# A change to a kernel

A Trainium2 kernel in Tile for eight cores. Each change is traced through the code before it is run; then its result is given, and at the end why.

## The inputs

From the reference program:

~~~python
D_MODEL = 1024
BATCH = 1
SEQ = 512
DEPTH = 2
HEAD_DIM = 64
NSA_HEADS = 8
NSA_KV_HEADS = 2
NSA_WIDTH = NSA_HEADS * HEAD_DIM
NSA_KV_WIDTH = NSA_KV_HEADS * HEAD_DIM
CMP_BLOCK = 32
CMP_STRIDE = 16
CMP_HIDDEN = 256
SEL_BLOCK = 64
SEL_TOPK = 16
WINDOW = 512
NSA_Q_BLOCK = 64
DIFF_HEADS = 4
DIFF_QK_WIDTH = 2 * DIFF_HEADS * HEAD_DIM
DIFF_V_WIDTH = DIFF_HEADS * 2 * HEAD_DIM
DIFF_Q_BLOCK = 128
D_FF = -(-8 * D_MODEL // (3 * 256)) * 256
ROPE_THETA = 500000.0
ROPE_FRACTION = 4
ALPHA = (2 * DEPTH) ** 0.25
BETA = (8 * DEPTH) ** -0.25
EPS = 1e-5
NEG_INF = -1e30
FORCE_SCORE = 1e9
IN_SIZES = (NSA_WIDTH, NSA_KV_WIDTH, NSA_KV_WIDTH, NSA_KV_WIDTH, NSA_KV_WIDTH,
            NSA_KV_WIDTH, NSA_KV_WIDTH, NSA_HEADS * 3,
            DIFF_QK_WIDTH, DIFF_QK_WIDTH, DIFF_V_WIDTH, 2 * D_MODEL)
IN_COLS = sum(IN_SIZES)
kernel_name = "hybrid_nsa_diffattn_deepnorm_adaln"
_drawn_inputs = setup_float32
def setup_float32(seed: int = 0) -> dict:
    key = jax.random.key(0)
    ks = jax.random.split(key, 24)
    nrm = lambda k, shape, s: jax.random.normal(k, shape, jnp.float32) * s
    L = DEPTH
    return {
        "x": nrm(ks[0], (BATCH, SEQ, D_MODEL), 1.0),
        "c": nrm(ks[1], (BATCH, D_MODEL), 1.0),
        "w_ada": nrm(ks[2], (L, D_MODEL, 6 * D_MODEL), 0.1 * D_MODEL ** -0.5),
        "b_ada": nrm(ks[3], (L, 6 * D_MODEL), 0.01),
        "w_in": nrm(ks[4], (L, D_MODEL, IN_COLS), D_MODEL ** -0.5),
        "cmp_pe_k": nrm(ks[5], (L, CMP_BLOCK, HEAD_DIM), 0.1),
        "cmp_w1_k": nrm(ks[6], (L, CMP_BLOCK * HEAD_DIM, CMP_HIDDEN), (CMP_BLOCK * HEAD_DIM) ** -0.5),
        "cmp_w2_k": nrm(ks[7], (L, CMP_HIDDEN, HEAD_DIM), CMP_HIDDEN ** -0.5),
        "cmp_pe_v": nrm(ks[8], (L, CMP_BLOCK, HEAD_DIM), 0.1),
        "cmp_w1_v": nrm(ks[9], (L, CMP_BLOCK * HEAD_DIM, CMP_HIDDEN), (CMP_BLOCK * HEAD_DIM) ** -0.5),
        "cmp_w2_v": nrm(ks[10], (L, CMP_HIDDEN, HEAD_DIM), CMP_HIDDEN ** -0.5),
        "diff_lambda": nrm(ks[11], (L, 4, HEAD_DIM), 0.1),
        "diff_norm_g": 1.0 + nrm(ks[12], (L, 2 * HEAD_DIM), 0.02),
        "w_branch_nsa": nrm(ks[13], (L, NSA_WIDTH, D_MODEL), BETA * NSA_WIDTH ** -0.5),
        "w_branch_diff": nrm(ks[14], (L, DIFF_V_WIDTH, D_MODEL), BETA * DIFF_V_WIDTH ** -0.5),
        "w_out": nrm(ks[15], (L, D_MODEL, D_MODEL), BETA * D_MODEL ** -0.5),
        "ln1_g": 1.0 + nrm(ks[16], (L, D_MODEL), 0.02),
        "ln1_b": nrm(ks[17], (L, D_MODEL), 0.01),
        "w_ffn_in": nrm(ks[18], (L, D_MODEL, 2 * D_FF), D_MODEL ** -0.5),
        "w_ffn_out": nrm(ks[19], (L, D_FF, D_MODEL), BETA * D_FF ** -0.5),
        "ln2_g": 1.0 + nrm(ks[20], (L, D_MODEL), 0.02),
        "ln2_b": nrm(ks[21], (L, D_MODEL), 0.01),
    }
def setup_float32(seed=0):
    import zlib
    import numpy as np
    out = dict(_drawn_inputs(seed))
    spreads = {}
    factors = {'b_ada': 5.884,
     'cmp_pe_k': 8.0,
     'cmp_w1_k': 8.0,
     'cmp_w2_k': 7.938,
     'cmp_pe_v': 8.0,
     'cmp_w1_v': 3.2,
     'diff_lambda': 4.672,
     'diff_norm_g': 28.269,
     'ln1_b': 3.658,
     'ln2_b': 3.727}
    for name, (base, spread) in spreads.items():
        noise = np.random.default_rng([zlib.crc32(name.encode()), seed]).standard_normal(out[name].shape)
        drawn = base * np.exp(spread * noise) if base else spread * noise
        out[name] = __import__('jax').numpy.asarray(drawn.astype(out[name].dtype))
    for name, factor in factors.items():
        out[name] = (out[name] * factor).astype(out[name].dtype)
    return out
def setup_inputs():
    return {k: jnp.asarray(v).astype(jnp.bfloat16) for k, v in setup_float32(0).items()}
~~~

## The kernel

This version passes the check below. Parts that the changes do not touch are left out, as marked.

~~~python
import math
import numpy as np
import ml_dtypes
import concourse.bass as bass
from concourse import mybir
F32 = mybir.dt.float32
BF = mybir.dt.bfloat16
I32 = mybir.dt.int32
ALU = mybir.AluOpType
ACTF = mybir.ActivationFunctionType
AX = mybir.AxisListType
GROUPS = [list(range(8))]
L = 2
D = 1024
S = 512
T = 256
NCH = S // T
DFF = 2816
FS = DFF // 8
ALPHA = (2 * L) ** 0.25
EPS = 1e-5
NEG = -1e30
O_Q, O_KC, O_VC, O_KS, O_VS, O_KW, O_VW, O_G, O_DQ, O_DK, O_DV, O_GM = (
    0, 512, 640, 768, 896, 1024, 1152, 1280, 1304, 1816, 2328, 2840)
RS2, RS1, RS0 = 0.44615368488869167, -1.3883659445001801, 1.9422574701146118
FFT = [(0, 128), (128, 128), (256, 96)]
def input_shard_spec():
    ax = ("core_a", "core_b", "hbm")
    return {
        "c": (None, ax),
        "w_ada": (None, ax, None),
        "w_branch_nsa": (None, None, ax),
        "w_branch_diff": (None, None, ax),
        "w_out": (None, ax, None),
        "w_ffn_out": (None, ax, None),
    }
def _tables():
# ... lines 38 to 40 left out
    C = np.ones((128, S), np.float32)
# ... lines 42 to 72 left out
    def __init__(self, slots):
        self.free = {}
        self.slots = {k: [(0.0, i) for i in range(n)] for k, n in slots.items()}
        self.got = {}
        self.jobs = []
        self.ev = {}
        self.cols = []
        self.seq = 0
        self.curt = 0.0
    def add(self, prio, gen):
        j = {"p": prio, "g": gen, "t": self.curt, "e": None, "n": self.seq, "op": None, "held": {}}
        self.seq += 1
        self.jobs.append(j)
        at = self.curt
        self.step(j)
        self.curt = at
# ... lines 89 to 178 left out
def kernel(tc, ins, outs):
    nc = tc.nc
    V, A, PE, SP, G = nc.vector, nc.scalar, nc.tensor, nc.sync, nc.gpsimd
# ... lines 182 to 192 left out
    with ExitStack() as es:
        W = es.enter_context(tc.sbuf_pool(name="W", bufs=1))
        K = es.enter_context(tc.sbuf_pool(name="K", bufs=2))
        B2 = es.enter_context(tc.sbuf_pool(name="B2", bufs=2))
        R3 = es.enter_context(tc.sbuf_pool(name="R3", bufs=2))
        PM = es.enter_context(tc.psum_pool(name="PM", bufs=4))
        PT = es.enter_context(tc.psum_pool(name="PT", bufs=1))
        PO = es.enter_context(tc.psum_pool(name="PO", bufs=1))
        def allgather(dst, src, stream, pattern="R p f -> S p R f"):
            with tc.collective(replica_groups=GROUPS, shared_outs=[dst], sems=1, stream=stream) as cc:
                (recv,) = cc.sems
                inc = cc.remote_dma_broadcast_einops(dst, src, remote_sem=recv, repeat=pattern)
                cc.wait_inc(recv, inc, acquire=[dst])
        def alltoall(dst, src, stream, pattern):
            with tc.collective(replica_groups=GROUPS, shared_outs=[dst], sems=1, stream=stream) as cc:
                (recv,) = cc.sems
                inc = cc.remote_dma_broadcast_einops(dst, src, remote_sem=recv, rearrange=pattern)
                cc.wait_inc(recv, inc, acquire=[dst])
        def psmm(name="mm"):
            return PM.tile([128, 512], F32, name=name, tag="mm")
        NATT = 6
        S_ = Sched({"mm": 4, "tr": 4, "po": 4, "att": NATT, "rp": 2, "br": 1})
        def fill(n):
            for _ in range(n):
                PE.matmul(pob[0][:, 128:256], ones2[:], ones2[:], start=True, stop=True)
        S_.fill = fill
        rod = [nc.dram_tensor(f"rod{c}", (8, 32, D), BF, kind="Internal") for c in range(NCH)]
        trb = [PT.tile([128, 1024], BF, name=f"tr{b}", tag=f"tr{b}") for b in range(2)]
        pob = [PO.tile([128, 512], F32, name=f"po{b}", tag=f"po{b}") for b in range(2)]
        def trs():
            i = S_.got["tr"]
            return trb[i % 2][:, (i // 2) * 512:(i // 2 + 1) * 512]
        def pos_():
            i = S_.got["po"]
            return pob[i % 2][:, (i // 2) * 256:(i // 2 + 1) * 256]
# ... lines 228 to 230 left out
        def load(dst, src, us, cond=None, lim=4.0, key=None, q=None):
# ... lines 232 to 238 left out
            for prev, pus in reversed(flight):
                acc += pus
                if acc > lim:
                    tc.add_manual_dep(ins_.ins, prev.ins.name, mybir.DependencyInfo(
                        mybir.DependencyClass.Sync, mybir.DependencyReason.DATA), reason="load pacing")
                    break
            if gate:
                tc.add_manual_dep(ins_.ins, gate.pop().ins.name, mybir.DependencyInfo(
# ... lines 247 to 252 left out
        cT = W.tile([128, 1], BF, name="cT")
        load(cT[:], ins["c"][0:1, :].rearrange("a p -> p a"), 0.1, q=A)
        wadaA = W.tile([128, 2048], BF, name="wadaA", tag="shE")
        wadaB = W.tile([128, 4096], BF, name="wadaB", tag="shB")
        wadaC = W.tile([128, 6144], BF, name="wadaC", tag="shA")
        load(wadaA[:], ins["w_ada"][0, :, 0:2048], 1.6, lim=30, key="ada0")
        CST = W.tile([128, 516], BF, name="CST")
# ... lines 260 to 263 left out
        v1 = W.tile([128, 128], BF, name="v1")
# ... lines 265 to 267 left out
        xt = W.tile([128, 4, D], BF, name="xt", tag="shC")
# ... lines 269 to 271 left out
        pe4 = W.tile([64, 128], BF, name="pe4")
        CS = W.tile([128, 2, S], BF, name="CS")
        Ct, St = CS[:, 0, :], CS[:, 1, :]
        v2 = W.tile([34, 128], BF, name="v2")
        dmask = W.tile([128, 256], BF, name="dmask")
        lamv = W.tile([128, L, 4, 64], BF, name="lamv")
        def col(l, off, n):
            return ins["w_in"][l].rearrange("(a p) f -> p a f", p=128)[:, :, bass.ds(off, n)]
        def load_proj(l, lim):
            p = W.tile([128, 8, 768], BF, name=f"wp{l}", tag="shC" if l else "wp0")
            if l == 0:
                v = W.tile([128, 8, 259], BF, name="wv0")
                t1 = W.tile([128, 16, 128], BF, name="w10")
            else:
                comb = W.tile([128, 4120], BF, name="comb", tag="shD")
                v = comb[:, 0:2072].rearrange("p (a f) -> p a f", a=8)
                t1 = comb[:, 2072:4120].rearrange("p (a f) -> p a f", a=16)
            t2 = W.tile([128, 64], BF, name=f"w2{l}")
# ... lines 290 to 292 left out
            yield
            half = (sp % 2) * 128
            def cmpw(kind, n1, n2):
                load(t1[:, :, :], ins[n1][l].rearrange("(a p) j -> p a j", p=128)[:, :, bass.ds(half, 128)], 1.5, cond=s_kind == kind, lim=lim, key=(l, "w1"))
                load(t2[:], ins[n2][l, bass.ds(half, 128), :], 0.1, cond=s_kind == kind, lim=lim)
            cmpw(0, "cmp_w1_k", "cmp_w2_k")
            load(p[:, :, 128:192], col(l, s_g * 64 + O_KS, 64), 0.73, lim=lim)
            load(p[:, :, 192:256], col(l, s_g * 64 + O_KW, 64), 0.73, lim=lim, key=(l, "kT"))
            cmpw(1, "cmp_w1_v", "cmp_w2_v")
            if l == 0:
                load(CS[:], cst_d[:, 516:1540].rearrange("p (a s) -> p a s", a=2), 0.8, lim=lim, key="CS")
                load(dmask[:], dm_d[bass.ds(s_s, 1)].rearrange("o p k -> p (o k)"), 0.2, lim=lim)
                load(v2[0:16, :], ins["ln2_g"][:, :].rearrange("l (t p) -> (l t) p", p=128), 0.1)
                load(v2[16:32, :], ins["ln2_b"][:, :].rearrange("l (t p) -> (l t) p", p=128), 0.1)
                load(v2[32:34, :], ins["diff_norm_g"][:, :], 0.05, key="v2")
                load(lamv[:], ins["diff_lambda"][:, :, :].rearrange("l a d -> (l a d)").partition_broadcast(128), 0.36, key="lamv")
            load(p[:, :, 384:512], col(l, s_h * 128 + O_DK, 128), 1.46, lim=lim, key=(l, "dk"))
            load(p[:, :, 256:384], col(l, s_h * 128 + O_DQ, 128), 1.46, lim=lim, key=(l, "dq"))
            load(v[:, :, 128:256], col(l, s_h * 128 + O_DV, 128), 1.46, lim=lim)
            load(v[:, :, 0:64], col(l, s_g * 64 + O_VS, 64), 0.73, lim=lim)
            load(v[:, :, 64:128], col(l, s_g * 64 + O_VW, 64), 0.73, lim=lim)
            load(v[:, :, 256:259], col(l, sp * 3 + O_G, 3), 0.45, lim=lim, key=(l, "V"))
            yield
            load(p[:, :, 512:640], col(l, sp * 128 + O_GM, 128), 1.46, lim=lim)
            load(p[:, :, 640:768], col(l, sp * 128 + O_GM + D, 128), 1.46, lim=lim, key=(l, "gm"))
        def load_mid(l, lim):
            bnr = ins["w_branch_nsa"][l].rearrange("(h d) f -> d h f", d=64)
            wbn[l] = W.tile([128, 8, 128], BF, name=f"wbn{l}", tag="shE" if l else "wbn0")
            load(wbn[l][0:64], bnr, 0.73, lim=lim)
            load(wbn[l][64:128], bnr, 0.73, lim=lim)
            wbd[l] = W.tile([128, 4, 128], BF, name=f"wbd{l}")
            load(wbd[l][:], ins["w_branch_diff"][l].rearrange("(h d) f -> d h f", d=128), 0.73, lim=lim)
            wo[l] = W.tile([128, D], BF, name=f"wo{l}")
            load(wo[l][:], ins["w_out"][l], 0.8, lim=lim, key=(l, "mid"))
        def load_ffn(l, lim):
            fi = W.tile([128, 8, 2 * FS], BF, name=f"wfi{l}", tag="shA" if l else "wfi0")
            fin = ins["w_ffn_in"][l].rearrange("(a p) f -> p a f", p=128)
            for hh in range(2):
                ks = slice(hh * 4, hh * 4 + 4)
                load(fi[:, ks, 0:FS], fin[:, ks, bass.ds(sp * FS, FS)], 1.1, lim=lim)
                load(fi[:, ks, FS:], fin[:, ks, bass.ds(sp * FS + DFF, FS)], 1.1, lim=lim, key=(l, "wfi"))
            fo = W.tile([128, 3, D], BF, name=f"wfo{l}", tag="shB" if l else "wfo0")
            load(fo[:, 0:2, :], ins["w_ffn_out"][l, 0:256].rearrange("(a p) f -> p a f", p=128), 1.6, lim=lim)
            load(fo[0:96, 2, :], ins["w_ffn_out"][l, 256:352], 0.6, lim=lim, key=(l, "wfo"))
            wfi[l], wfo[l] = fi, fo
        for ll in range(L):
            for kind, nm_ in enumerate(("cmp_pe_k", "cmp_pe_v")):
                o = (ll * 2 + kind) * 16
                load(pe4[o:o + 16, :], ins[nm_][ll].rearrange("(a two) d -> a (two d)", two=2), 0.05, lim=30, key="pe4", q=G)
        lp0 = load_proj(0, 6.0)
        next(lp0)
        sc_ = W.tile([128, 1], F32, name="sc_")
        scb = W.tile([128, 1], BF, name="scb")
        adam = [W.tile([128, 16], F32, name="adam0"), W.tile([128, 80], F32, name="adam1")]
        adar = [W.tile([128, 8, 16], F32, name="adar0"), W.tile([128, 8, 80], F32, name="adar1")]
        ada = W.tile([128, 96], F32, name="ada")
        g0 = W.tile([128, 8], F32, name="g0")
        VT1 = W.tile([128, 128], F32, name="VT1")
        VT2 = W.tile([128, 34], F32, name="VT2")
        peT = W.tile([128, 64], BF, name="peT")
        xT = W.tile([128, 8, S], BF, name="xT", tag="shD")
        xa0 = W.tile([128, NCH, 8, 32], BF, name="xa0")
        ones2 = W.tile([128, 128], BF, name="ones2")
        dupi = W.tile([64, 128], BF, name="dupi")
        dupr = W.tile([64, 128], BF, name="dupr")
        Cq = W.tile([128, NCH, 128], BF, name="Cq")
        Sq = W.tile([128, NCH, 128], BF, name="Sq")
        def mk(shape, name):
            return W.tile(shape, F32, name=name)
        lam, ng = mk([128, L], "lam"), mk([128, L], "ng")
        for nm_, n_ in (("o1", 96), ("hg", 96), ("a1", 32), ("a2", 32), ("g1", 16), ("b1", 16), ("g2", 16), ("b2", 16)):
            own[nm_] = mk([128, n_], "own_" + nm_)
        st = {}
        LAG = 8.0
        PT_ = {}
        def P(l, stage, c):
            return l * 100 + stage * 8 + c * LAG + PT_.get((l, int(round(stage * 100)), c), 0.0)
        def vop(fn, cost=0.07):
            yield ("V", cost)
            fn()
        def chain(*fns, cost=0.07):
            for f in fns:
                yield ("V", cost)
                f()
        def cp(dst, src):
            (A.copy if S_.eng == "A" else V.tensor_copy)(dst, src)
        def j_vec():
            yield ("at", arr["v1"])
            yield ("PE", 0.1, ("tr",))
            ps = trs()
            PE.transpose(ps[:, 0:128], v1[:], ident)
            yield ("V", 0.2, (), ("tr",))
            V.tensor_copy(VT1[:], ps[:, 0:128])
            yield ("set", "VT1")
        def j_vec2():
            yield ("at", arr["v2"])
            yield ("PE", 0.1, ("tr",))
            ps = trs()
            PE.transpose(ps[:, 0:34], v2[:], ident[0:34, 0:34])
            yield ("V", 0.1, (), ("tr",))
            V.tensor_copy(VT2[:], ps[:, 0:34])
            yield ("set", "VT2")
        def j_pe():
            yield ("at", arr["pe4"])
            yield ("PE", 0.1, ("tr",))
            ps = trs()
            PE.transpose(ps[:, 0:64], pe4[:], ident[0:64, 0:64])
            yield ("V", 0.1, (), ("tr",))
            V.tensor_copy(peT[:], ps[:, 0:64])
            yield ("set", "peT")
        def j_ada(part):
            tiles = list(range(16)) if part == 0 else list(range(16, 96))
            yield ("at", arr["ada0" if part == 0 else "ada1"])
            if part == 0:
                yield ("A", 0.25)
                A.activation(sc_[:], cT[:], ACTF.Tanh, scale=0.5)
                yield from chain(
                    lambda: V.tensor_scalar(sc_[:], sc_[:], 0.5, 0.5, op0=ALU.mult, op1=ALU.add),
                    lambda: V.tensor_tensor(scb[:], sc_[:], cT[:], op=ALU.mult))
            yield ("PE", 0.03 * len(tiles), ("mm",))
            ps = psmm()
            for j, t in enumerate(tiles):
                wt, t0 = (wadaA, 0) if t < 16 else (wadaB, 16) if t < 48 else (wadaC, 48)
                PE.matmul(ps[:, j:j + 1], wt[:, (t - t0) * 128:(t - t0 + 1) * 128], scb[:], start=True, stop=True)
            yield ("V", 0.15, (), ("mm",))
            cpy = V.tensor_copy(adam[part][:], ps[:, 0:len(tiles)])
            allgather(adar[part][:], adam[part][:], f"ada{part}")
            if part == 0:
                gate.append(cpy)
                yield ("set", "adam0")
            yield ("set", ("adar", part), 1.0 if part == 0 else 4.0)
            yield ("ev", ("adar", part), "VT1")
            a, b = tiles[0], tiles[-1] + 1
            yield ("V", 0.2 if part == 0 else 0.7)
            V.tensor_reduce(ada[:, a:b], adar[part][:].rearrange("p r t -> p t r"), axis=AX.X, op=ALU.add)
            yield ("V", 0.1)
            V.tensor_tensor(ada[:, a:b], ada[:, a:b], VT1[:, a:b], op=ALU.add)
            if part == 0:
                yield ("V", 0.07)
                V.tensor_scalar(g0[:], ada[:, 8:16], 1.0, None, op0=ALU.add)
            yield ("set", ("ada", part))
        def j_x(c, k):
            yield ("at", arr["xt", c])
            yield ("PE", 0.43, ("tr",))
            ps = trs()
            for kk in range(2):
                for t in range(2):
                    PE.transpose(ps[:, (2 * kk + t) * 128:(2 * kk + t + 1) * 128], xt[:, 2 * c + t, (k + kk) * 128:(k + kk + 1) * 128], ident)
            yield (("V", "A"), (0.33, 0.62), (), ("tr",))
            cp(xT[:, k:k + 2, c * T:(c + 1) * T], ps[:].rearrange("p (a t) -> p a t", a=2))
            yield ("set", ("xT", c, k))
        def j_aff(c, u, k):
            yield ("ev", ("ada", 0), ("xT", c, k - k % 2))
            yield (("V", "A"), (0.2, 0.55))
            if S_.eng == "V":
                V.tensor_scalar(u[:, k, :], xT[:, k, c * T:(c + 1) * T], g0[:, k:k + 1], ada[:, k:k + 1], op0=ALU.mult, op1=ALU.add)
            else:
                A.activation(u[:, k, :], xT[:, k, c * T:(c + 1) * T], ACTF.Identity, scale=g0[:, k:k + 1], bias=ada[:, k:k + 1])
            yield ("set", ("u", c, k))
        def j_u0(c):
            if c == 1:
                yield ("ev", ("kT", 0, 0))
            u = B2.tile([128, 8, T], BF, name="u", tag="xn", bufs=3)
            UT[0, c] = u
            for k in range(8):
                S_.add(P(0, -1 if c == 0 else 1.8, 0), j_aff(c, u, k))
            yield ("ev",) + tuple(("u", c, k) for k in range(8))
            yield ("set", ("U", 0, c))
        def j_xa0():
            yield ("ev",) + tuple(("xT", c, k) for c in range(2) for k in range(0, 8, 2))
            for c in range(NCH):
                yield ("V", 0.2)
                V.tensor_scalar(xa0[:, c], xT[:, :, bass.ds(vp * 32 + c * T, 32)], ALPHA, None, op0=ALU.mult)
            yield ("set", "xa0")
# ... lines 467 to 471 left out
            def lt(ap):
                return ap.rearrange("p (l t) -> p l t", l=2)
# ... lines 474 to 488 left out
        def j_lam():
# ... lines 490 to 495 left out
            yield ("V", 0.3)
            V.tensor_reduce(sm[:], pr[:], axis=AX.X, op=ALU.add)
            yield ("A", 0.25)
            A.activation(sm[:], sm[:], ACTF.Exp)
            for l in range(L):
                li = 0.8 - 0.6 * math.exp(-0.3 * l)
                yield from chain(
                    lambda: V.tensor_tensor(lam[:, l:l + 1], sm[:, l, 1:2], sm[:, l, 0:1], op=ALU.subtract),
                    lambda: V.tensor_scalar(lam[:, l:l + 1], lam[:, l:l + 1], -li, None, op0=ALU.add),
                    lambda: V.tensor_scalar(ng[:, l:l + 1], VT2[:, 32 + l:33 + l], 1.0 - li, None, op0=ALU.mult))
            yield ("set", "lam")
        def j_rope():
            yield ("at", arr["CS"])
            for c in range(NCH):
                yield ("V", 0.15)
                V.tensor_copy(Cq[:, c, :], Ct[:, bass.ds(v_s * 128 + c * T, 128)])
                yield ("V", 0.15)
                V.tensor_copy(Sq[:, c, :], St[:, bass.ds(v_s * 128 + c * T, 128)])
            yield ("set", "CS")
        def j_pec(l):
            d = st[l]
            yield ("ev", "peT")
            yield ("at", arr[l, "w1"])
            pet = K.tile([128, 16], BF, name="pet", tag="pet")
            yield ("V", 0.07)
            V.memset(d["kcmpT"][:, 15:16], 0.0)
            V.tensor_copy(pet[:], peT[:, bass.ds(v_kind * 16 + l * 32, 16)])
            yield ("PE", 0.4, ("mm",))
            ps = psmm()
            for a in range(16):
                PE.matmul(ps[:, 0:1], w1[l][:, a, :], pet[:, a:a + 1], start=a == 0, stop=a == 15)
            yield ("V", 0.07, (), ("mm",))
            V.tensor_copy(d["pec"][:], ps[:, 0:1])
            yield ("set", ("pec", l))
        def rsqrt_ops(v, n, out, tagn):
            it = R3.tile([128, 32], I32, name="rsi", tag="rsi", bufs=4)
            a = R3.tile([128, 32], F32, name="rsa", tag="rsa", bufs=4)
            t = R3.tile([128, 32], F32, name="rst", tag="rst", bufs=4)
            ys = R3.tile([128, 32], F32, name="rsy", tag="rsy", bufs=4)
            y = it[:, 0:n].bitcast(F32)
            return [
                lambda: V.tensor_scalar(it[:, 0:n], v.bitcast(I32), -0.5, float(0x5F300000), op0=ALU.mult, op1=ALU.add),
                lambda: V.tensor_tensor(a[:, 0:n], y, y, op=ALU.mult),
                lambda: V.tensor_tensor(t[:, 0:n], a[:, 0:n], v, op=ALU.mult),
                lambda: V.tensor_scalar(ys[:, 0:n], y, RS2, None, op0=ALU.mult),
                lambda: V.scalar_tensor_tensor(a[:, 0:n], t[:, 0:n], RS1 / RS2, t[:, 0:n], op0=ALU.add, op1=ALU.mult),
                lambda: V.scalar_tensor_tensor(out, a[:, 0:n], RS0 / RS2, ys[:, 0:n], op0=ALU.add, op1=ALU.mult)]
        def tok(l, uT, k, lo=0, n=T):
            if l == 0:
                return uT[:, k, lo:lo + n]
            return uT[:].rearrange("p r (t k) -> p k (r t)", k=8)[:, k, lo:lo + n]
        def fm_mm(l, t, uT):
            ps = psmm()
            for k in range(8):
                PE.matmul(ps[:, 0:T], wp[l][:, k, t * 128:(t + 1) * 128], tok(l, uT, k), start=k == 0, stop=k == 7)
            return ps
        def j_kc(l, c):
            d, uT, o = st[l], UT[l, c], c * T
            yield ("at", arr[l, "q"])
            yield ("PE", 0.95, ("mm",))
            ps = fm_mm(l, 0, uT)
            raw = B2.tile([64, T], BF, name="qraw", tag="qraw")
            d["qraw", c] = raw
            yield ("A", 0.42)
            A.mul(raw[:], ps[0:64, 0:T], 0.125)
            S_.add(P(l, 0.4, c), j_qrot(l, c))
            yield (("V", "A"), (0.33, 0.42))
            if c == 0:
                cp(d["kc"][64:128, 0:T - 1], ps[64:128, 1:T])
            else:
                cp(d["kc"][64:128, o - 1:o + T - 1], ps[64:128, 0:T])
            yield (("A", "V"), (0.42, 0.33), (), ("mm",))
            cp(d["kc"][0:64, o:o + T], ps[64:128, 0:T])
            n0, nn = (0, 15) if c == 0 else (15, 16)
            yield ("ev", ("pec", l))
            yield ("PE", 0.42, ("mm",))
            ps = psmm()
            for a in range(16):
                b0 = n0 * 16 + 2 * a
                PE.matmul(ps[:, 0:nn], w1[l][:, a, :], d["kc"][:, b0:b0 + 16 * (nn - 1) + 1:16], start=a == 0, stop=a == 15)
            h = R3.tile([128, 16], F32, name="ch", tag="ch")
            h2 = R3.tile([128, 16], F32, name="ch2", tag="ch2")
            hb = R3.tile([128, 16], BF, name="chb", tag="chb")
            m = B2.tile([64, 80], F32, name="cm", tag="cm")
            yield ("V", 0.2, (), ("mm",))
            V.memset(hb[:], 0.0)
            V.memset(m[:], 0.0)
            V.tensor_scalar(h[:, 0:nn], ps[:, 0:nn], d["pec"][:], None, op0=ALU.add)
            yield from chain(
                lambda: V.tensor_tensor(h2[:, 0:nn], h[:, 0:nn], h[:, 0:nn], op=ALU.mult),
                lambda: V.tensor_scalar(h2[:, 0:nn], h2[:, 0:nn], 0.044715, 1.0, op0=ALU.mult, op1=ALU.add),
                lambda: V.tensor_tensor(h2[:, 0:nn], h2[:, 0:nn], h[:, 0:nn], op=ALU.mult))
            yield ("A", 0.22)
            A.activation(h2[:, 0:nn], h2[:, 0:nn], ACTF.Tanh, scale=math.sqrt(2.0 / math.pi))
            yield from chain(
                lambda: V.tensor_scalar(h2[:, 0:nn], h2[:, 0:nn], 0.5, 0.5, op0=ALU.mult, op1=ALU.add),
                lambda: V.tensor_tensor(hb[:, 0:nn], h2[:, 0:nn], h[:, 0:nn], op=ALU.mult))
            yield ("PE", 0.2, ("mm",))
            ps = psmm()
            PE.matmul(ps[0:64, 0:16], w2[l][:], hb[:], start=True, stop=True)
            PE.matmul(ps[0:16, 64:128], hb[:], w2[l][:], start=True, stop=True)
            yield ("V", 0.25, (), ("mm",))
            V.tensor_copy(m[:, 0:16], ps[0:64, 0:16])
            V.tensor_copy(m[0:16, 16:80], ps[0:16, 64:128])
            r = B2.tile([64, 8, 80], F32, name="cr", tag="cr", bufs=1)
            allgather(r[:], m[:], f"x{c}")
            yield ("set", ("cr", l, c), 3.0)
            yield ("ev", ("cr", l, c))
            own4 = B2.tile([64, 4, 80], F32, name="cr4", tag="cr4")
            yield ("V", 0.3)
            V.tensor_copy(own4[:], r[:, bass.ds(v_g * 4, 4), :])
            co = 16 * c
            yield ("V", 0.2)
            V.tensor_tensor(d["kcmpT"][:, co:co + nn], own4[:, 0, 0:nn], own4[:, 1, 0:nn], op=ALU.add)
            V.tensor_tensor(d["vcmp"][:, c, :], own4[0:16, 2, 16:80], own4[0:16, 3, 16:80], op=ALU.add)
            yield ("set", ("cmp", l, c))
        def j_rot(l, c, t, dst, rawname, scale, Cc, Sc, n, key ):
            uT = UT[l, c]
            yield ("at", arr[l, key])
            yield ("PE", 0.95 if n == T else 0.48, ("mm",))
            if n == T:
                ps = fm_mm(l, t, uT)
            else:
                ps = psmm()
                for k in range(8):
                    if l == 0:
                        rhs = uT[:, k, bass.ds(pe_s * 128, 128)]
                    else:
                        rhs = uT[:].rearrange("p r (t k) -> p k r t", k=8)[:, k, bass.ds(pe_s * 4, 4), :]
                    PE.matmul(ps[:, 0:n], wp[l][:, k, t * 128:(t + 1) * 128], rhs, start=k == 0, stop=k == 7)
            raw = B2.tile([128, n], BF, name=rawname, tag=rawname)
            yield ("A", 0.2 + n * 0.00083, (), ("mm",))
            A.mul(raw[:], ps[:, 0:n], scale)
            yield ("ev", "CS")
            t1 = R3.tile([128, T], BF, name="rp1", tag="rp1")
            t2 = R3.tile([128, T], BF, name="rp2", tag="rp2")
            yield ("V", 0.4 if n == T else 0.28, ("rp",))
            V.tensor_tensor(t1[:, 0:n], raw[:], Cc, op=ALU.mult)
            V.tensor_tensor(t2[:, 0:n], raw[:], Sc, op=ALU.mult)
            yield ("PE", 0.22 if n == T else 0.11, ("mm",), ("rp",))
            ps = psmm()
            PE.matmul(ps[:, 0:n], ident, t1[:, 0:n], start=True, stop=False)
            PE.matmul(ps[:, 0:n], rotm, t2[:, 0:n], start=False, stop=True)
            yield (("A", "V"), (0.2 + n * 0.00083, 0.07 + n * 0.00102), (), ("mm",))
            cp(dst, ps[:, 0:n])
            yield ("set", (key, l, c))
        def j_dupm():
            yield ("at", arr["xt", 0])
            for r in range(2):
                yield ("V", 0.07)
                V.tensor_copy(dupi[:, r * 64:(r + 1) * 64], ident[0:64, 0:64])
                V.tensor_copy(dupr[:, r * 64:(r + 1) * 64], rotm[0:64, 0:64])
            yield ("set", "dupm")
        def j_qrot(l, c):
            d, o = st[l], c * T
            raw = d["qraw", c]
            yield ("ev", "CS", "dupm")
            t1 = R3.tile([128, T], BF, name="rp1", tag="rp1")
            t2 = R3.tile([128, T], BF, name="rp2", tag="rp2")
            yield ("V", 0.4, ("rp",))
            V.tensor_tensor(t1[0:64], raw[:], Ct[0:64, o:o + T], op=ALU.mult)
            V.tensor_tensor(t2[0:64], raw[:], St[0:64, o:o + T], op=ALU.mult)
            yield ("PE", 0.22, ("mm",), ("rp",))
            ps = psmm()
            PE.matmul(ps[:, 0:T], dupi[:], t1[0:64], start=True, stop=False)
            PE.matmul(ps[:, 0:T], dupr[:], t2[0:64], start=False, stop=True)
            yield (("A", "V"), (0.42, 0.33), (), ("mm",))
            cp(d["q", c][:], ps[:, 0:T])
            yield ("set", ("q", l, c))
        def j_v(l, c, j):
            d, uT = st[l], UT[l, c]
            yield ("at", arr[l, "V"])
            yield ("PE", 0.95, ("mm",))
            ps = psmm()
            for k in range(8):
                PE.matmul(ps[:, 0:259], tok(l, uT, k, j * 128, 128), wv[l][:, k, :], start=k == 0, stop=k == 7)
            gt = d["gt", c]
            yield (("A", "V"), (0.42, 0.33))
            cp(d["V"][:, 2 * c + j, :], ps[:, 0:256])
            yield ("A", 0.22, (), ("mm",))
            A.activation(gt[:, j, :], ps[:, 256:259], ACTF.Tanh, scale=0.5)
            yield ("V", 0.07)
            V.tensor_scalar(gt[:, j, :], gt[:, j, :], 0.5, 0.5, op0=ALU.mult, op1=ALU.add)
            yield ("set", ("V", l, c, j))
        def j_gm(l, c, j):
            uT = UT[l, c]
            yield ("at", arr[l, "gm"])
            yield ("PE", 0.95, ("mm",))
            ps = fm_mm(l, 4 + j, uT)
            yield ("A", 0.42, (), ("mm",))
            A.activation(st[l]["gm", c][:, j, :], ps[:, 0:T], ACTF.Tanh, scale=0.5)
            yield ("set", ("gm", l, c, j))
        def soft(nk, ps, name):
            nm = R3.tile([128, 1], F32, name="nm", tag="nm", bufs=6)
            yield ("V", 0.08 + nk * 0.00104)
            V.tensor_reduce(nm[:], ps[:, 0:nk], axis=AX.X, op=ALU.max, negate=True)
            p = R3.tile([128, 512], BF, name="p", tag="p", bufs=NATT)
            ls = R3.tile([128, 1], F32, name="ls", tag="ls", bufs=12)
            yield ("A", 0.3 + nk * 0.00083, (), ("mm",))
            A.activation(p[:, 0:nk], ps[:, 0:nk], ACTF.Exp, bias=nm[:], accum_out=ls[:])
            rl = R3.tile([128, 1], F32, name="rl", tag="rl", bufs=12)
            return p, ls, rl
        def pvj(p, ls, rl, nb, vfn, dn):
            yield ("PE", nb * 0.11, ("tr",))
            V.reciprocal(rl[:], ls[:])
            tr = trs()
            for b in range(nb):
                PE.transpose(tr[:, b * 128:(b + 1) * 128], p[:, b * 128:(b + 1) * 128], ident)
            pT = R3.tile([128, 512], BF, name="pT", tag="pT", bufs=NATT)
            yield (("V", "A"), (0.08 + nb * 0.068, 0.2 + nb * 0.106), (), ("tr",))
            cp(pT[:, 0:nb * 128], tr[:, 0:nb * 128])
            yield ("PE", nb * (0.055 if dn == 64 else 0.1), ("po",))
            po = pos_()
            for b in range(nb):
                PE.matmul(po[:, 0:dn], pT[:, b * 128:(b + 1) * 128], vfn(b), start=b == 0, stop=b == nb - 1)
            return po
        def j_diffm(l, c, m):
            d = st[l]
            yield ("ev", ("dk", l, c), ("dq", l, c), "lam")
            dq, od = d["dq", c], d["odt", c]
            nb = 2 * (c + 1)
            nk = nb * 128
            rs = slice(m * 64, m * 64 + 64)
            yield ("PE", 0.1 + nk * 0.00045, ("mm", "att"))
            ps = psmm()
            PE.matmul(ps[:, 0:nk], dq[rs, :], d["dk"][rs, 0:nk], start=True, stop=False)
            PE.matmul(ps[:, nk - 256:nk], ident, dmask[:], start=False, stop=True)
            p, ls, rl = yield from soft(nk, ps, "d")
            yield ("ev", ("V", l, c, 0), ("V", l, c, 1))
            po = yield from pvj(p, ls, rl, nb, lambda b: d["V"][:, b, 128:256], 128)
            if m == 0:
                yield ("V", 0.26, (), ("po", "att"))
                V.tensor_scalar(od[:], po[:, 0:128], rl[:], None, op0=ALU.mult)
            else:
                yield ("V", 0.07)
                V.tensor_tensor(rl[:], rl[:], lam[:, l:l + 1], op=ALU.mult)
                yield ("ev", ("odm", l, c, 0))
                yield ("V", 0.26, (), ("po", "att"))
                V.scalar_tensor_tensor(od[:], po[:, 0:128], rl[:], od[:], op0=ALU.mult, op1=ALU.add)
            yield ("set", ("odm", l, c, m))
        def j_diff(l, c):
            d = st[l]
            msg, od = d["msg", c], d["odt", c]
            yield ("ev", ("odm", l, c, 1))
            sq = R3.tile([128, 128], F32, name="sq", tag="sq", bufs=1)
            ss = R3.tile([128, 1], F32, name="ss", tag="ss")
            rr = R3.tile([128, 1], F32, name="rr", tag="rr")
            yield ("V", 0.25)
            V.scalar_tensor_tensor(sq[:], od[:], 1.0, od[:], op0=ALU.mult, op1=ALU.mult, accum_out=ss[:])
            yield from chain(lambda: V.tensor_scalar(ss[:], ss[:], 1.0 / 128, EPS, op0=ALU.mult, op1=ALU.add))
            yield from chain(*rsqrt_ops(ss[:], 1, rr[:], "d"))
            odb = R3.tile([128, 128], BF, name="odb", tag="odb")
            yield ("V", 0.2)
            V.tensor_scalar(odb[:], od[:], rr[:, 0:1], None, op0=ALU.mult)
            yield ("PE", 0.11, ("tr",))
            tr = trs()
            PE.transpose(tr[:, 0:128], odb[:], ident)
            yield ("V", 0.2, (), ("tr",))
            V.tensor_scalar(msg[:, 128:256], tr[:, 0:128], ng[:, l:l + 1], None, op0=ALU.mult)
            yield ("set", ("od", l, c))
        def j_nsa(l, c, j, br):
            d = st[l]
            yield ("ev", ("q", l, c), ("kT", l, c))
            q, gt = d["q", c], d["gt", c]
            on = d["on", c][0]
            i = 2 * c + j
            nk = (i + 1) * 128
            qs = slice(j * 128, (j + 1) * 128)
            os_ = on[:, j * 64:(j + 1) * 64]
            rs = slice(br * 64, br * 64 + 64)
            yield ("PE", 0.1 + nk * 0.00045, ("mm", "att"))
            ps = psmm()
            PE.matmul(ps[:, 0:nk], q[rs, qs], d["kT"][rs, 0:nk], start=True, stop=False)
            PE.matmul(ps[:, nk - 128:nk], ident, tri, start=False, stop=True)
            p, ls, rl = yield from soft(nk, ps, "n")
            yield ("ev", ("V", l, c, 0), ("V", l, c, 1))
            po = yield from pvj(p, ls, rl, i + 1, lambda b: d["V"][:, b, br * 64:br * 64 + 64], 64)
            yield ("V", 0.07)
            V.tensor_tensor(rl[:], rl[:], gt[:, j, 1 + br:2 + br], op=ALU.mult)
            if br == 0:
                yield ("V", 0.2, (), ("po", "att"))
                V.tensor_scalar(os_, po[:, 0:64], rl[:], None, op0=ALU.mult)
            else:
                yield ("ev", ("on", l, c, j, 0))
                yield ("V", 0.2, (), ("po", "att"))
                V.scalar_tensor_tensor(os_, po[:, 0:64], rl[:], os_, op0=ALU.mult, op1=ALU.add)
            yield ("set", ("on", l, c, j, br))
        def j_cmp(l, c, j):
            d = st[l]
            yield ("ev", ("q", l, c), ("cmp", l, c), ("V", l, c, j))
            qraw, gt = d["qraw", c], d["gt", c]
            on, onb = d["on", c]
            i = 2 * c + j
            qs = slice(j * 128, (j + 1) * 128)
            os_ = on[:, j * 64:(j + 1) * 64]
            nn = 16 * (c + 1)
            yield ("PE", 0.2, ("mm", "att"))
            ps = psmm()
            PE.matmul(ps[:, 0:nn], qraw[:, qs], d["kcmpT"][:, 0:nn], start=True, stop=False)
            PE.matmul(ps[:, 0:nn], ident, cmask[:, i, 0:nn], start=False, stop=True)
            p, ls, rl = yield from soft(nn, ps, "c")
            yield ("PE", 0.1 * (c + 1), ("tr",))
            V.reciprocal(rl[:], ls[:])
            tr = trs()
            pT = R3.tile([16, 2, 128], BF, name="pTc", tag="pTc", bufs=3)
            for b in range(c + 1):
                PE.transpose(tr[0:16, b * 128:(b + 1) * 128], p[:, b * 16:(b + 1) * 16], ident)
            yield (("V", "A"), (0.08 + (c + 1) * 0.068, 0.2 + (c + 1) * 0.106), (), ("tr",))
            cp(pT[:, 0:c + 1, :], tr[0:16, 0:(c + 1) * 128].rearrange("p (b q) -> p b q", q=128))
            yield ("PE", 0.06 * (c + 1), ("po",))
            po = pos_()
            for b in range(c + 1):
                PE.matmul(po[:, 0:64], pT[:, b, :], d["vcmp"][:, b, :], start=b == 0, stop=b == c)
            yield ("V", 0.07)
            V.scalar_tensor_tensor(rl[:], rl[:], gt[:, j, 0:1], anyv[:, i:i + 1], op0=ALU.mult, op1=ALU.mult)
            yield ("ev", ("on", l, c, j, 1))
            yield ("V", 0.2, (), ("po", "att"))
            V.scalar_tensor_tensor(onb[:, j * 64:(j + 1) * 64], po[:, 0:64], rl[:], os_, op0=ALU.mult, op1=ALU.add)
            yield ("set", ("onb", l, c, j))
        def j_send(l, c):
            d = st[l]
            yield ("ev", ("onb", l, c, 0), ("onb", l, c, 1))
            msg, onb = d["msg", c], d["on", c][1]
            yield ("PE", 0.11, ("tr",))
            tr = trs()
            PE.transpose(tr[:, 0:128], onb[:], ident)
            yield ("V", 0.2, (), ("tr",))
            V.tensor_copy(msg[:, 0:128], tr[:, 0:128])
            yield ("ev", ("od", l, c))
            r1 = B2.tile([128, 8, 256], BF, name="r1", tag="ex", bufs=5)
            d["r1", c] = r1
            allgather(r1[:], msg[:], f"r1{c}")
            yield ("set", ("r1", l, c), 2.6)
        def j_branch(l, c):
            d = st[l]
            yield ("at", arr[l, "mid"])
            yield ("ev", ("r1", l, c), ("gm", l, c, 0), ("gm", l, c, 1))
            r1, gm = d["r1", c], d["gm", c]
            z1 = R3.tile([128, T], BF, name="z1", tag="z1", bufs=1)
            z2 = R3.tile([128, T], BF, name="z2", tag="z2", bufs=1)
            z = B2.tile([128, T], BF, name="z", tag="z")
            d["z", c] = z
            yield ("PE", 0.65, ("mm", "mm", "br"))
            pn = [psmm(), psmm()]
            for h in range(8):
                for j in range(2):
                    rs = slice(j * 64, j * 64 + 64)
                    PE.matmul(pn[j][:, 0:128], wbn[l][rs, h, :], r1[rs, h, 0:128], start=h == 0, stop=h == 7)
            yield ("V", 0.4, (), ("mm", "mm"))
            for j in range(2):
                js = slice(j * 128, j * 128 + 128)
                V.scalar_tensor_tensor(z1[:, js], gm[:, 0, js], 1.0, pn[j][:, 0:128], op0=ALU.add, op1=ALU.mult)
            yield ("PE", 0.45, ("mm",))
            pd = psmm()
            for h in range(4):
                PE.matmul(pd[:, 0:T], wbd[l][:, h, :], r1[:, 2 * h:2 * h + 2, 128:256], start=h == 0, stop=h == 3)
            yield ("V", 0.33, (), ("mm",))
            V.scalar_tensor_tensor(z2[:], gm[:, 1, :], 1.0, pd[:, 0:T], op0=ALU.add, op1=ALU.mult)
            yield ("V", 0.2, (), ("br",))
            V.tensor_tensor(z[:], z1[:], z2[:], op=ALU.add)
            yield ("set", ("z", l, c))
        def pair_out(dst, m, ps):
            cp(dst[:, :, m:m + 2, :], ps[:].rearrange("p (m s t) -> p s m t", m=2, s=8))
        def j_wo(l, c, m):
            d = st[l]
            yield ("ev", ("z", l, c))
            if ("pz", c) not in d:
                d["pz", c] = B2.tile([128, 8, 8, 32], BF, name="pz", tag="ex", bufs=5)
# ... lines 864 to 871 left out
        def bk(ap):
            return ap.rearrange("p (k o) -> p k o", o=1).to_broadcast([128, 8, 32])
        def bt(ap):
            return ap.rearrange("p (o t) -> p o t", o=1).to_broadcast([128, 8, 32])
        def k3(tile_):
            return tile_[:].rearrange("p (k t) -> p k t", k=8)
        def sum_norm(l, c, src, stream, gain, res, g, b, key):
            r = B2.tile([128, 8, T], BF, name="rs", tag="ex", bufs=5)
# ... lines 880 to 886 left out
            h = B2.tile([128, T], F32, name="h1", tag="h1")
# ... lines 888 to 891 left out
            hb = R3.tile([128, T], BF, name="hb", tag="hb")
            sq = R3.tile([128, T], BF, name="hsq", tag="hsq")
# ... lines 894 to 901 left out
            mu = R3.tile([128, 32], F32, name="mu", tag="mu")
            vv = R3.tile([128, 32], F32, name="vv", tag="vv")
            rr = R3.tile([128, 32], F32, name="rr2", tag="rr2")
# ... lines 905 to 914 left out
            t = R3.tile([128, T], F32, name="nt", tag="nt")
# ... lines 916 to 918 left out
            u = B2.tile([128, T], BF, name="uo", tag="uo")
# ... lines 920 to 924 left out
        def gather_u(u, c):
            U = B2.tile([128, 8, 256], BF, name="U", tag="xn", bufs=3)
            allgather(U[:], u[:], f"u{c}")
            return U
        def resid(h, rr, s, b):
            xo = B2.tile([128, T], F32, name="xo", tag="xo", bufs=4)
            yield ("V", 0.34)
            V.tensor_tensor(k3(h), k3(h), bt(rr[:]), op=ALU.mult)
            yield ("V", 0.34)
            V.tensor_tensor(k3(h), k3(h), bk(s), op=ALU.mult)
            yield ("V", 0.34)
            V.tensor_tensor(k3(xo), k3(h), bk(b), op=ALU.add)
            return xo
        def vec8(name, l, off=0):
            return own[name][:, off + l * 8:off + l * 8 + 8]
        def j_mix(l, c):
            d = st[l]
            yield ("ev",) + tuple(("pz", l, c, m) for m in range(0, 8, 2)) + ("own",)
            def xa():
                return xa0[:, c] if l == 0 else k3(st[l - 1]["xa", c])
            u, h, rr = yield from sum_norm(l, c, d["pz", c], f"r2{c}", own["hg"][:, l * 48 + 16:l * 48 + 24],
                                           (xa, ("xa0" if l == 0 else ("xa", l, c),)), vec8("g1", l), vec8("b1", l), ("r2", l, c))
            d["U", c] = gather_u(u, c)
            yield ("set", ("Uf", l, c), 2.4)
            d["x1", c] = yield from resid(h, rr, vec8("a1", l), vec8("a1", l, 16))
            yield ("set", ("x1", l, c))
        def j_ffi(l, c, i):
# ... lines 952 to 954 left out
            if i == 0:
                d["hid", c] = B2.tile([128, 3, T], BF, name="hid", tag="hid")
# ... lines 957 to 964 left out
            th = R3.tile([128, T], F32, name="th", tag="th", bufs=3)
# ... lines 966 to 972 left out
        def j_ffm(l, c, m):
# ... lines 974 to 976 left out
            if ("po8", c) not in d:
                d["po8", c] = B2.tile([128, 8, 8, 32], BF, name="po8", tag="ex", bufs=5)
# ... lines 979 to 987 left out
        def j_ff(l, c):
# ... lines 989 to 998 left out
            ot = B2.tile([32, D], BF, name="ot", tag="ot")
# ... lines 1000 to 1015 left out
        def j_tail(c, q, u, ot):
# ... lines 1017 to 1023 left out
            ro = B2.tile([32, 8, 256], BF, name="ro", tag="ex", bufs=5)
# ... lines 1025 to 1029 left out
        def j_layer(l, c):
            if c == 0:
                d = {}
                d["kT"] = K.tile([128, S], BF, name="kT", tag="kT")
                d["dk"] = K.tile([128, S], BF, name="dk", tag="dk")
                d["V"] = K.tile([128, 4, 256], BF, name="Vt", tag="Vt")
                d["kc"] = K.tile([128, S], BF, name="kcx", tag="kcx")
                d["kcmpT"] = K.tile([64, 32], BF, name="kcmpT", tag="kcmpT")
                d["vcmp"] = K.tile([16, 2, 64], BF, name="vcmp", tag="vcmp")
                d["pec"] = K.tile([128, 1], F32, name="pec", tag="pec")
# ... lines 1040 to 1043 left out
            d["gm", c] = B2.tile([128, 2, T], BF, name="gm", tag="gm")
            d["gt", c] = B2.tile([128, 2, 3], F32, name="gt", tag="gt")
            d["q", c] = B2.tile([128, T], BF, name="q", tag="q")
            d["dq", c] = B2.tile([128, 128], BF, name="dq", tag="dq")
            d["msg", c] = B2.tile([128, 256], BF, name="m1", tag="m1")
            d["odt", c] = R3.tile([128, 128], F32, name="od", tag="od")
            d["on", c] = (R3.tile([128, 128], F32, name="on", tag="on"), R3.tile([128, 128], BF, name="onb", tag="onb"))
            Cc, Sc = Ct[:, o:o + T], St[:, o:o + T]
            a = S_.add
            a(P(l, 0, c), j_kc(l, c))
            a(P(l, 0.1, c), j_rot(l, c, 3, d["dk"][:, o:o + T], "dkr", 1.0, Cc, Sc, T, "dk"))
            a(P(l, 0.2, c), j_rot(l, c, 2, d["dq", c][:], "dqr", 0.125, Cq[:, c, :], Sq[:, c, :], 128, "dq"))
            for j in range(2):
                a(P(l, 0.3 + 0.01 * j, c), j_v(l, c, j))
            a(P(l, 0.5, c), j_rot(l, c, 1, d["kT"][:, o:o + T], "kr", 1.0, Cc, Sc, T, "kT"))
            for m in range(2):
                a(P(l, 1 + 0.05 * m, c), j_diffm(l, c, m))
# ... lines 1061 to 1098 left out
        def j_load1():
            yield ("ev", ("ada", 1), "xa0", ("U", 0, 1), "own")
            yield ("SP", 0.1)
            clk[0] = max(clk[0], S_.now)
            for _ in load_proj(1, 3.0):
                pass
            load_mid(1, 3.0)
            load_ffn(1, 3.0)
            S_.add(P(1, -1, 0), j_layer(1, 0))
            S_.add(P(1, -1, 1), j_layer(1, 1))
# ... lines 1109 to 1125 left out
~~~

## The check

Each version is built for the chip and then run in the instruction-level simulator with its race detector on. The run must end, and the outputs must be finite and agree with the reference within bounds. A version can fail by a data race, a semaphore race, a deadlock, NaN or inf, wrong values, a read of memory that it has not written, or a refusal by the build. The simulator fills memory that was never written with NaN and refuses most reads of bytes that still belong to an earlier tile. Tile gives a tile its slot at its first write; tiles of one tag take their slots in the order in which the code first writes them, while other ready work may be reordered; a deadlock over slots is found when the kernel is built. The race detector takes semaphore waits and drains, with what follows from them, as order. Queue order serves between TensorE's matmuls and transposes, except in the row-tile case below; on another engine it does not order a compute instruction's write after an earlier compute instruction's read, whatever the distance. It also counts as data races, when nothing orders them, two engines on one PSUM bank and 32-partition quadrant, reads included; two matmuls from different row tiles of one tiling mode into one bank and quadrant; and two Pool instructions in which different Q7 cores both read or both write the same 16 partitions, the cores being counted from each operand's start partition. A wait on an engine's compute instruction covers its earlier compute instructions. Most reads of SBUF or PSUM bytes last written under another tensor's name are refused, padding included.

## Change 1, to the kernel above

~~~diff
--- before.py
+++ after.py
@@ -364,7 +364,7 @@
             own[nm_] = mk([128, n_], "own_" + nm_)
         st = {}
         LAG = 8.0
-        PT_ = {}
+        PT_ = {(0, -200, 0): -22, (0, -100, 0): 40, (0, -100, 1): -344, (0, -90, 0): -68, (0, 0, 0): -4, (0, 0, 1): -164, (0, 10, 0): -52, (0, 10, 1): 64, (0, 20, 0): 176, (0, 20, 1): -98, (0, 30, 0): -136, (0, 30, 1): -388, (0, 31, 0): -196, (0, 31, 1): -20, (0, 40, 0): 46, (0, 40, 1): -110, (0, 50, 0): 236, (0, 50, 1): -60, (0, 60, 0): -30, (0, 60, 1): -208, (0, 100, 0): 32, (0, 100, 1): -68, (0, 105, 0): 106, (0, 105, 1): -244, (0, 110, 0): -114, (0, 110, 1): 4, (0, 120, 0): -120, (0, 120, 1): -294, (0, 122, 0): -296, (0, 122, 1): -168, (0, 125, 0): -54, (0, 125, 1): -390, (0, 130, 0): -82, (0, 130, 1): -258, (0, 132, 0): 138, (0, 132, 1): 120, (0, 135, 0): -166, (0, 135, 1): -104, (0, 140, 0): -348, (0, 142, 0): 120, (0, 170, 0): 166, (0, 180, 0): 68, (0, 200, 0): 176, (0, 200, 1): -278, (0, 300, 0): -198, (0, 300, 1): 38, (0, 310, 0): 40, (0, 320, 0): -8, (0, 330, 0): -218, (0, 350, 0): 38, (0, 350, 1): -152, (0, 352, 0): -184, (0, 352, 1): -362, (0, 354, 0): -204, (0, 354, 1): -46, (0, 356, 0): 186, (0, 356, 1): -70, (0, 400, 0): -342, (0, 400, 1): -28, (0, 600, 0): -78, (0, 600, 1): -188, (0, 610, 0): 100, (0, 610, 1): -450, (0, 620, 0): -34, (0, 620, 1): -394, (0, 700, 0): 104, (0, 700, 1): 64, (0, 702, 0): 96, (0, 702, 1): -244, (0, 704, 0): 102, (0, 704, 1): -504, (0, 706, 0): 90, (0, 706, 1): -16, (0, 800, 0): 132, (0, 800, 1): -448, (1, -100, 0): 208, (1, -100, 1): 104, (1, 0, 0): -106, (1, 0, 1): -16, (1, 10, 0): -180, (1, 10, 1): -266, (1, 20, 0): -150, (1, 20, 1): -90, (1, 30, 0): -178, (1, 30, 1): 22, (1, 31, 0): 32, (1, 31, 1): -172, (1, 40, 0): -100, (1, 40, 1): 270, (1, 50, 0): -126, (1, 50, 1): 20, (1, 60, 0): -14, (1, 60, 1): 296, (1, 100, 0): -160, (1, 100, 1): -134, (1, 105, 0): -78, (1, 105, 1): -154, (1, 110, 0): -348, (1, 110, 1): -4, (1, 120, 0): -58, (1, 120, 1): -160, (1, 122, 0): -44, (1, 122, 1): -190, (1, 125, 0): -264, (1, 125, 1): -200, (1, 130, 0): -180, (1, 130, 1): -12, (1, 132, 0): -84, (1, 132, 1): -192, (1, 135, 0): -92, (1, 135, 1): -70, (1, 200, 0): -34, (1, 200, 1): -134, (1, 300, 0): -90, (1, 300, 1): 104, (1, 350, 0): 202, (1, 350, 1): -170, (1, 352, 0): -128, (1, 352, 1): -8, (1, 354, 0): -188, (1, 354, 1): -150, (1, 356, 0): 124, (1, 356, 1): -216, (1, 400, 0): -238, (1, 400, 1): -138, (1, 600, 0): 28, (1, 600, 1): 54, (1, 610, 0): 90, (1, 610, 1): 122, (1, 620, 0): -186, (1, 620, 1): -40, (1, 700, 0): -268, (1, 700, 1): -16, (1, 702, 0): -40, (1, 702, 1): 392, (1, 704, 0): -222, (1, 704, 1): -116, (1, 706, 0): -126, (1, 706, 1): 68, (1, 800, 0): -138, (1, 800, 1): 48, (1, 900, 1): -6}
         def P(l, stage, c):
             return l * 100 + stage * 8 + c * LAG + PT_.get((l, int(round(stage * 100)), c), 0.0)
         def vop(fn, cost=0.07):
~~~

### Trace

1. There is one hunk. `PT_ = {}` becomes a table keyed `(l, int(round(stage*100)), c)`. `P(l, stage, c)` already adds `PT_.get(...)`, so job priorities move by up to about 500. No instruction, shape, pool tag, bank, semaphore or index is edited. What can change is the order in which jobs emit their code, and through it slot order and engine choice in `cp`.

2. Key legality. `P(l, 0.31, c)` gives `int(round(31.0)) = 31`, and the table holds `(0, 31, 0)`. `P(0, -1, 0)` gives -100, also present. Missing keys fall to 0.0. Negative priorities are plain numbers. The lookup closes at `PT_.get(..., 0.0)`.

3. Does anything lean on chunk 0 preceding chunk 1 without an event? `j_diffm(l,1)` waits for `("dk", l, c)` with c=1 and then reads `d["dk"][rs, 0:512]`, whose first 256 columns belong to chunk 0. `j_kc(l,1)` starts its blocks at `n0 = 15`, so at column 240, which chunk 0 writes. `j_nsa` and `j_cmp` are similar for `kT`, `V`, `kcmpT` and `vcmp`. If chunk 1 were emitted first, these would read unwritten bytes.

4. Layer 0, by numbers. `j_kc`: chunk 0 at 0-4 = -4; chunk 1 at 8-164 = -156, so chunk 1 outranks it (taking lower as sooner, since `run` is left out). But `j_u0(1)` has `yield ("ev", ("kT", 0, 0))`, and chunk 0's kT is at 4+236 = 240. Chunk 1's `u` therefore does not exist until the late kT job of chunk 0 ends, itself behind `arr["CS"]`. Chunk 0's `j_kc` at -4 needs only `q` for its `kc` writes. Columns 240 to 255 come first on this reading.

5. Layer 0 `dk`: chunk 0 at 0.8-52 = -51.2, chunk 1 at 8.8+64 = 72.8, in order. `V`: chunk 0 at -133.6 and -193.5; chunk 1 at -377.6 and -9.5. The first chunk-1 half may precede chunk 0, but `j_diffm` and `j_nsa` wait for `("V", l, c, 0), ("V", l, c, 1)`, and the second half, -9.5, ranks behind both chunk-0 jobs. `kT` of chunk 0 is forced by step 4. The compressed rows of chunk 0 start well earlier, with `j_pec` boosted too.

6. Layer 1: `j_kc` -6 against 92, `dk` -79 against -157. Chunk order is set mostly by which `U` arrives first. Late layer-0 jobs favour chunk 1 (stage 8: 196 against -376), while the branch and mix stages favour chunk 0 (-174 against 70; -310 against 12). Chunk 0 starts earlier and has the smaller attention. `j_ff`, part of `j_layer` and the dispatcher are left out, so a reversal cannot be derived; it remains a residual risk.

7. Slots. `xn` has 3: `u(c)` is last read before `j_branch(l,c)` can run, because that waits for `gm` and `r1`, and `r1` follows `onb` and `od`. `U` is read only after that, so about one tile per chunk is needed at a time. `ex` has 5: r1 to pz, pz to rs, po8 to rs need at most two per chunk, so four, before the `ro` tiles of `j_tail`, which share the tag. `cr` has one slot; its reader `V.tensor_copy(own4[:], ...)` depends by data on no later `cr`, so a wait there likely ends.

8. Can jobs hold resources in a circle? `j_nsa` br 1, `j_cmp` and `j_diffm` m=1 hold `po` and `att` while waiting for a partner. The keys invert some apparent partners: `(0,105,1)` gives -227.6 before `(0,100,1)` at -52, and the attention call sites are partly left out. There are 4 `po` and 6 `att`. Four waiters holding all `po` would block the partners. Whether they arrive together depends on the dispatcher; low-priority jobs may still fill idle engines. No circle follows from the printed lines.

9. PSUM and races. `trs()` and `pos_()` pack two halves per bank, as before; Tile orders same-bank accesses of two engines from whatever code order results. Reordered RAW, WAR and WAW are tracked the same way. The `P` argument reaches addresses and semaphores only through the emitted order, and every core builds the same order, so collective streams match.

10. Weighing. The riskiest access is chunk 1's read of chunk-0 `kc`/`dk` columns without its own event; in layer 0 `("ev", ("kT", 0, 0))` in `j_u0` and the ranks close it, in layer 1 only chunk timing does. Next is the `po` hold. Neither becomes a certain failure, and the arithmetic is unchanged. The forecast is a pass, with an unwritten read or a deadlock as the alternatives.

Verdict before the run: it passes the check (chance of passing: 66 in 100).

### Result

The version read memory that it had not written, or went out of bounds.

~~~text
concourse.bass_interp.WorkerFailure: Worker process crashed during simulation: 1 (exit code 1), 2 (exit code 1), 3 (exit code 1), 4 (exit code 1), 5 (exit code 1), 6 (exit code 1), 7 (exit code 1), 8 (exit code 1)
Worker 1 raised RuntimeError: Attempt to read data for sbuf tensor dk_1135 (id: 173) accessed memory that's partially uninitialized
(The other workers' errors are in this exception's `raised`, and on stderr.)
~~~

## Trying a fix

Step 3 names the fault: `dk_1135` is a `d["dk"]` tile, read over `0:512` with one half unwritten. The message names no layer; step 6's open order fits. Each reader must wait for both chunks, so `kT`, `V`, `cmp` and `kc` readers need it too.

~~~diff
--- before.py
+++ after.py
@@ -567,6 +567,7 @@
             yield (("A", "V"), (0.42, 0.33), (), ("mm",))
             cp(d["kc"][0:64, o:o + T], ps[64:128, 0:T])
+            yield ("set", ("kcx", l, c))
             n0, nn = (0, 15) if c == 0 else (15, 16)
-            yield ("ev", ("pec", l))
+            yield ("ev", ("pec", l), ("kcx", l, 0))
             yield ("PE", 0.42, ("mm",))
             ps = psmm()
@@ -712,5 +713,5 @@
         def j_diffm(l, c, m):
             d = st[l]
-            yield ("ev", ("dk", l, c), ("dq", l, c), "lam")
+            yield ("ev", ("dk", l, 0), ("dk", l, c), ("dq", l, c), "lam")
             dq, od = d["dq", c], d["odt", c]
             nb = 2 * (c + 1)
@@ -722,5 +723,5 @@
             PE.matmul(ps[:, nk - 256:nk], ident, dmask[:], start=False, stop=True)
             p, ls, rl = yield from soft(nk, ps, "d")
-            yield ("ev", ("V", l, c, 0), ("V", l, c, 1))
+            yield ("ev", ("V", l, 0, 0), ("V", l, 0, 1), ("V", l, c, 0), ("V", l, c, 1))
             po = yield from pvj(p, ls, rl, nb, lambda b: d["V"][:, b, 128:256], 128)
             if m == 0:
@@ -756,5 +757,5 @@
         def j_nsa(l, c, j, br):
             d = st[l]
-            yield ("ev", ("q", l, c), ("kT", l, c))
+            yield ("ev", ("q", l, c), ("kT", l, 0), ("kT", l, c))
             q, gt = d["q", c], d["gt", c]
             on = d["on", c][0]
@@ -769,5 +770,5 @@
             PE.matmul(ps[:, nk - 128:nk], ident, tri, start=False, stop=True)
             p, ls, rl = yield from soft(nk, ps, "n")
-            yield ("ev", ("V", l, c, 0), ("V", l, c, 1))
+            yield ("ev", ("V", l, 0, 0), ("V", l, 0, 1), ("V", l, c, 0), ("V", l, c, 1))
             po = yield from pvj(p, ls, rl, i + 1, lambda b: d["V"][:, b, br * 64:br * 64 + 64], 64)
             yield ("V", 0.07)
@@ -783,5 +784,5 @@
         def j_cmp(l, c, j):
             d = st[l]
-            yield ("ev", ("q", l, c), ("cmp", l, c), ("V", l, c, j))
+            yield ("ev", ("q", l, c), ("cmp", l, 0), ("cmp", l, c), ("V", l, c, j))
             qraw, gt = d["qraw", c], d["gt", c]
             on, onb = d["on", c]
~~~

Every printed reader of a tile filled by both chunks now follows chunk 0's writes as well, under any priorities. The new waits for `dk`, `kT`, `cmp` and `kcx` hold no counted resource. The wait for `V` holds only `att`, which `j_v` does not need. The remaining risk is that the shifted job order brings four `po` holders together, all waiting for partners, or shows a fault in left-out code. A pass is more likely. Chance of passing: 77 in 100.

The patched version was refused by the build.

~~~text
RuntimeError: stuck: [(-42.400000000000006, ('PE', 0.165, ('po',))), (-72.24, ('ev', ('on', 1, 1, 0, 0))), (-82.0, ('ev', ('on', 1, 1, 0, 1))), (106.4, ('PE', 0.3304, ('mm', 'att'))), (-73.44, ('ev', ('on', 1, 1, 1, 0))), (48.8, ('PE', 0.2, ('mm', 'att'))), (-10.0, ('ev', ('onb', 1, 1, 0), ('onb', 1, 1, 1))), (236.0, ('ev', ('r1', 1, 1), ('gm', 1, 1, 0), ('gm', 1, 1, 1))), (-34.0, ('ev', ('z', 1, 1))), (128.16, ('ev', ('z', 1, 1))), (-13.680000000000007, ('ev', ('z', 1, 1))), (-79.52000000000001, ('ev', ('z', 1, 1))), (2.0, ('ev', ('pz', 1, 1, 0), ('pz', 1, 1, 2), ('pz', 1, 1, 4), ('pz', 1, 1, 6), 'own')), (210.0, ('ev', ('Uf', 1, 1))), (278.8, ('ev', ('Uf', 1, 1))), (117.6, ('ev', ('Uf', 1, 1))), (148.0, ('ev', ('hid', 1, 1, 0), ('hid', 1, 1, 1), ('hid', 1, 1, 2))), (556.16, ('ev', ('hid', 1, 1, 0), ('hid', 1, 1, 1), ('hid', 1, 1, 2))), (48.31999999999999, ('ev', ('hid', 1, 1, 0), ('hid', 1, 1, 1), ('hid', 1, 1, 2))), (232.48, ('ev', ('hid', 1, 1, 0), ('hid', 1, 1, 1), ('hid', 1, 1, 2))), (220.0, ('ev', ('po8', 1, 1, 0), ('po8', 1, 1, 2), ('po8', 1, 1, 4), ('po8', 1, 1, 6))), (65.76
~~~

### A second try, on top of the first

The build stops before simulation, so the run does not show whether the unwritten read is gone. What shows is the hold step 8 feared. All printed names are layer 1, chunk 1. The job at -42.4 has cost 0.165, three blocks of 0.055, so it is `j_nsa` br 0, j 0, asking for `po`. The jobs at -72.24 and -73.44 (br 1) and -82.0 (`j_cmp`) already hold `po` and `att` while waiting for `on` events. The first and third wait, directly or through one another, on the job that cannot get `po`. The job at 106.4 asks for `att`, and -73.44 waits for a br 0 result. The fourth `po` holder likely stands beyond the message's cut; `j_diffm` m=1 has the same pattern. Moving the wait before `po` only would still leave `att` held, so each partner wait belongs before `att`.

~~~diff
--- before.py
+++ after.py
@@ -715,4 +715,6 @@
             yield ("ev", ("dk", l, 0), ("dk", l, c), ("dq", l, c), "lam")
             dq, od = d["dq", c], d["odt", c]
+            if m == 1:
+                yield ("ev", ("odm", l, c, 0))
             nb = 2 * (c + 1)
             nk = nb * 128
@@ -731,5 +733,4 @@
                 yield ("V", 0.07)
                 V.tensor_tensor(rl[:], rl[:], lam[:, l:l + 1], op=ALU.mult)
-                yield ("ev", ("odm", l, c, 0))
                 yield ("V", 0.26, (), ("po", "att"))
                 V.scalar_tensor_tensor(od[:], po[:, 0:128], rl[:], od[:], op0=ALU.mult, op1=ALU.add)
@@ -759,4 +760,6 @@
             yield ("ev", ("q", l, c), ("kT", l, 0), ("kT", l, c))
             q, gt = d["q", c], d["gt", c]
+            if br == 1:
+                yield ("ev", ("on", l, c, j, 0))
             on = d["on", c][0]
             i = 2 * c + j
@@ -778,5 +781,4 @@
                 V.tensor_scalar(os_, po[:, 0:64], rl[:], None, op0=ALU.mult)
             else:
-                yield ("ev", ("on", l, c, j, 0))
                 yield ("V", 0.2, (), ("po", "att"))
                 V.scalar_tensor_tensor(os_, po[:, 0:64], rl[:], os_, op0=ALU.mult, op1=ALU.add)
@@ -786,4 +788,5 @@
             yield ("ev", ("q", l, c), ("cmp", l, 0), ("cmp", l, c), ("V", l, c, j))
             qraw, gt = d["qraw", c], d["gt", c]
+            yield ("ev", ("on", l, c, j, 1))
             on, onb = d["on", c]
             i = 2 * c + j
@@ -810,5 +813,4 @@
             yield ("V", 0.07)
             V.scalar_tensor_tensor(rl[:], rl[:], gt[:, j, 0:1], anyv[:, i:i + 1], op0=ALU.mult, op1=ALU.mult)
-            yield ("ev", ("on", l, c, j, 1))
             yield ("V", 0.2, (), ("po", "att"))
             V.scalar_tensor_tensor(onb[:, j * 64:(j + 1) * 64], po[:, 0:64], rl[:], os_, op0=ALU.mult, op1=ALU.add)
~~~

No printed job now waits for an event while it holds `po`. A holder of `att` waits only for `V` events, and `j_v` takes only `mm`, so neither count can close a circle. Partners still write `on`, `onb` and `od` in the same order, and at most six `p` tiles are live. The emitted order moves again, so a slot deadlock over `xn` or `ex`, or an unguarded read in left-out lines, could still show. A pass is likely. Chance of passing: 78 in 100.

The patched version passed the check.

The run confirms that the fully patched version builds and passes in the simulator; it was not run on a chip. The patch cures both faults and keeps the whole table. It gives up an overlap: `j_diffm` m=1, `j_nsa` br 1 and `j_cmp` now start their scores only after the partner's result. The hunks for `kc`, `V`, `kT` and `cmp` were not tested alone. In the first try, "Each reader must wait for both chunks" is too wide: the chunk-0 readers use only chunk 0's part, and the patch adds a real wait only for chunk 1. In the second try, "All printed names are layer 1, chunk 1" passes over `'own'`, which carries neither. The last number before the cut, 65.76, is also what the key `(1, 122, 0)` gives for layer 1, chunk 0, so unfinished jobs of both chunks are in the list. The fourth `po` holder is not printed, so the full circle is inferred.

## Why change 1 failed

Tile orders a read after writes already traced, so a read emitted before the write it needs gets no dependency on it. An event between the jobs fixes that order under any ranks. Before the change the ranks protected these lines: with `PT_ = {}` chunk 0 ranks ahead of chunk 1 by `LAG` at the same stage, and the table can reverse that. The message names no layer; that the read was layer 1's is inferred from the ranks.

The second fault has its own rule: jobs must not be able to hold every unit of a counted resource while they all wait for events of jobs which, directly or through others, still need a unit of it. Step 8 named the pattern. The change alone got through the build, and the order made by the new chunk-0 waits brought the circle about.

A chip would be harmed by the first fault: the program itself reads before the write, so the scores would use stale SBUF bytes (not run). The second never reaches a chip, since the build refuses it.

The trace in hindsight. Step 3 found the fault in `j_diffm(l,1)`. Step 6 then computed -79 against -157, the reversed order, and set it aside with "Chunk order is set mostly by which `U` arrives first". That was assumed. `j_load1` adds both layer-1 `j_layer` jobs together, and the stage-8 figures quoted there, 196 against -376, already favoured chunk 1, so "Chunk 0 starts earlier" was not secured for layer 1; no event printed in `j_rot` or `j_diffm` holds chunk 1 back for chunk 0. Step 6 demoted the finding to a residual risk, and step 10 left layer 1 to chunk timing.

Step 5 called layer-0 `V` safe because -9.5 ranks behind chunk 0's jobs; rank is no wait, and the patched version adds `("V", l, 0, 0)` and `("V", l, 0, 1)`. Its "in order" for layer-0 `dk` rested on rank in the same way. Step 5 likewise rested the compressed rows on chunk 0 starting earlier, and the patched version adds `("cmp", l, 0)`. Step 4 closed the layer-0 `kc` read by the `kT` event of chunk 0 and by rank; neither is a wait on the `kc` write, and the patched version adds `("kcx", l, 0)`.

Step 9's "Reordered RAW, WAR and WAW are tracked the same way" gives no cover here: a read emitted before its write is tracked as a WAR, which keeps the read first.

Step 8's second suspicion was sound. It named the jobs, the counts of 4 and 6 and the inverted keys, then left the outcome to the dispatcher. The build refused the first patch on that hold; the patched version waits for the partner before it takes `att`, so rank no longer decides.

To carry over. When a change moves priorities of jobs that emit Tile code, compare each read's full column range with the events its job waits for; a half written by another job without an event is protected only by the old order, unless the reading job is added after the write. Check too whether, under the new order, waiting jobs can hold so many units of a counted resource that the jobs they wait for cannot get what they still need; a hold that always leaves those jobs the units they need, or a wait for a job that needs only other resources which come free, is harmless.
